# A change to a kernel

A Trainium2 kernel in raw Bass. Each change is traced through the code before it is run; then its result is given, and at the end why.

## The inputs

From the reference program:

~~~python
D_MODEL = 1024
BATCH = 1
SEQ = 256
DEPTH = 2
GRID_W = 64
CTX_LEN = 256
MLA_HEADS = 8
QK_NOPE = 64
QK_ROPE = 32
V_DIM = 64
Q_LORA = 256
KV_LORA = 128
Q_BLOCK = 128
ROPE_BASE = 10000.0
ATTN_SCALE = (QK_NOPE + QK_ROPE) ** -0.5
ATTN_W = MLA_HEADS * V_DIM
POOL_WINDOWS = (2, 4, 8, 16)
POOL_GROUPS = 4
POOL_W = D_MODEL // 2
POOL_GC = POOL_W // POOL_GROUPS
IN_W = Q_LORA + KV_LORA + QK_ROPE + POOL_W
IN_SPLITS = (Q_LORA, Q_LORA + KV_LORA, Q_LORA + KV_LORA + QK_ROPE)
MIX_W = ATTN_W + POOL_W
FNET_GROUPS = 4
FNET_GC = D_MODEL // FNET_GROUPS
D_FF_DENSE = 2816
N_EXPERTS = 8
TOP_K = 2
D_FF_EXPERT = 3584
N_EVEN = (DEPTH + 1) // 2
N_ODD = DEPTH // 2
EPS = 1e-6
kernel_name = "hybrid_mla_pool_fnet_moe_prefix_dit"
_drawn_inputs = setup_inputs
def setup_inputs(seed: int = 0) -> dict:
    key = jax.random.key(seed)
    ks = iter(jax.random.split(key, 32))
    D = D_MODEL
    HQ = MLA_HEADS * (QK_NOPE + QK_ROPE)
    HKV = MLA_HEADS * (QK_NOPE + V_DIM)
    def nrm(shape, scale):
        return jax.random.normal(next(ks), shape, jnp.float32) * scale
    return {
        "x": nrm((BATCH, SEQ, D), 1.0),
        "c": nrm((BATCH, D), 1.0),
        "ctx": nrm((BATCH, CTX_LEN, D), 1.0),
        "c_ctx": nrm((D,), 1.0),
        "ada_w": nrm((DEPTH, D, 6 * D), 0.5 * D ** -0.5),
        "ada_b": nrm((DEPTH, 6 * D), 0.02),
        "norm_mix_g": 1.0 + nrm((DEPTH, D), 0.02),
        "norm_ffn_g": 1.0 + nrm((DEPTH, D), 0.02),
        "mix_in_w": nrm((N_EVEN, D, IN_W), D ** -0.5),
        "cq_norm_g": 1.0 + nrm((N_EVEN, Q_LORA), 0.02),
        "ckv_norm_g": 1.0 + nrm((N_EVEN, KV_LORA), 0.02),
        "w_uq": nrm((N_EVEN, Q_LORA, HQ), Q_LORA ** -0.5),
        "w_ukv": nrm((N_EVEN, KV_LORA, HKV), KV_LORA ** -0.5),
        "pool_w": nrm((N_EVEN, POOL_GROUPS, POOL_GC, POOL_GC), POOL_GC ** -0.5),
        "pool_scale": 1.0 + nrm((N_EVEN, POOL_W), 0.02),
        "mix_out_w": nrm((N_EVEN, MIX_W, D), MIX_W ** -0.5),
        "ffn_w1": nrm((N_EVEN, D, D_FF_DENSE), D ** -0.5),
        "ffn_w3": nrm((N_EVEN, D, D_FF_DENSE), D ** -0.5),
        "ffn_w2": nrm((N_EVEN, D_FF_DENSE, D), D_FF_DENSE ** -0.5),
        "fnet_out_w": nrm((N_ODD, D, D), D ** -0.5),
        "router_w": nrm((N_ODD, D, N_EXPERTS), D ** -0.5),
        "moe_w1": nrm((N_ODD, N_EXPERTS, D, D_FF_EXPERT), D ** -0.5),
        "moe_w3": nrm((N_ODD, N_EXPERTS, D, D_FF_EXPERT), D ** -0.5),
        "moe_w2": nrm((N_ODD, N_EXPERTS, D_FF_EXPERT, D), D_FF_EXPERT ** -0.5),
        "final_g": 1.0 + nrm((D,), 0.02),
    }
def setup_inputs(seed=0):
    import zlib
    import numpy as np
    out = dict(_drawn_inputs(seed))
    spreads = {}
    factors = {'ctx': 4.238,
     'norm_mix_g': 6.921,
     'norm_ffn_g': 4.216,
     'cq_norm_g': 8.0,
     'ckv_norm_g': 8.0,
     'pool_scale': 6.458,
     'final_g': 2.851}
    for name, (base, spread) in spreads.items():
        noise = np.random.default_rng([zlib.crc32(name.encode()), seed]).standard_normal(out[name].shape)
        drawn = base * np.exp(spread * noise) if base else spread * noise
        out[name] = __import__('jax').numpy.asarray(drawn.astype(out[name].dtype))
    for name, factor in factors.items():
        out[name] = (out[name] * factor).astype(out[name].dtype)
    return out
~~~

## The kernel

This version passes the check below. Parts that the changes do not touch are left out, as marked.

~~~python
import math
from contextlib import ExitStack
import numpy as np
import concourse.bass as bass
from concourse import mybir
F32 = mybir.dt.float32
F32R = mybir.dt.float32r
I32 = mybir.dt.int32
ALU = mybir.AluOpType
ACT = mybir.ActivationFunctionType
AX_X = mybir.AxisListType.X
P = 128
D = 1024
KD = D // P
T = 256
TC = 256
TA = T + TC
GRID_W = 64
HEADS, NOPE, ROPE, VD = 8, 64, 32, 64
QK = NOPE + ROPE
Q_LORA, KV_LORA = 256, 128
# ... lines 22 to 27 stand in the diff
BLOCK = 4 * P
BLOCKS = F_EXPERT // BLOCK
SCALE = float(QK) ** -0.5
EPS = 1e-6
CAP = 96
QUAD = 32
TRIPLES = CAP // QUAD
GROUP = 4
# ... lines 36 to 39 left out
PIECE = 2048
RING = 14 * PIECE
# ... lines 42 to 48 left out
MIXER_BUFFERS = {"mixin": 3, "mixout": 4, "fnet": 3}
# ... lines 50 to 61 left out
for _name, _n in (("ident", P), ("mean", P), ("before", P), ("rot", QK), ("iota8", EXPERTS),
                  ("slot_of", 2 * P), ("edge", NG * 2 * PAD), ("first_slot", MAX_ROUNDS + 1), ("eps", 1)):
# ... lines 64 to 71 left out
def expert_pieces():
    order = []
    for pair in range(3):
        order += [(w, 2 * pair + d, half) for half in range(2) for w in ("w1", "w3") for d in range(2)]
        if pair:
            order += [("w2", 2 * (pair - 1) + d, half) for d in range(2) for half in range(2)]
    order += [(w, 6, half) for half in range(2) for w in ("w1", "w3")]
    order += [("w2", 4 + d, half) for d in range(2) for half in range(2)]
    return order + [("w2", 6, half) for half in range(2)]
DENSE = dense_pieces()
EXPERT = expert_pieces()
assert BLOCKS == 7
# ... lines 84 to 96 left out
def constants():
    con = np.zeros((P, CONS), np.float32)
    def put(name, a):
        con[:a.shape[0], CON[name][0]:CON[name][1]] = a
    put("ident", np.eye(P))
    put("mean", np.full((P, P), 1.0 / D))
    put("before", np.triu(np.ones((P, P)), 1))
    rot = np.zeros((QK, QK))
    half = ROPE // 4
    for b in (NOPE, NOPE + ROPE // 2):
        for j in range(half):
            rot[b + half + j, b + j] = -1.0
            rot[b + j, b + half + j] = 1.0
    put("rot", rot)
    put("iota8", np.tile(np.arange(EXPERTS), (P, 1)))
    slots = np.concatenate([QUAD * g + np.arange(QUAD) for rows in Y_ROWS for g in rows])
    put("slot_of", np.tile(slots, (P, 1)))
    put("first_slot", np.tile(1.0 + CAP * np.arange(MAX_ROUNDS + 1), (P, 1)))
    put("eps", np.full((P, 1), EPS))
    t = np.arange(T)
    inv = (1.0 / (np.float32(10000.0) ** (np.arange(0, ROPE // 2, 2, dtype=np.float32) / np.float32(ROPE // 2))))
    inv = inv.astype(np.float32)
    angle = np.zeros((ROPE, T), np.float32)
    for b, position in ((0, t // GRID_W), (ROPE // 2, t % GRID_W)):
        a = inv[:, None] * position.astype(np.float32)[None, :]
        angle[b:b + half] = a
        angle[b + half:b + 2 * half] = a
    rope = np.concatenate([np.cos(angle), np.sin(angle)], axis=1).astype(np.float32)
    edge = np.ones((NG, 2, PAD))
    for g, w in enumerate(WINDOWS):
        count = np.clip(t - w // 2 + w, 0, T) - np.clip(t - w // 2, 0, T)
        edge[g] = w / np.stack([count[:PAD], count[-PAD:]])
# ... lines 129 to 135 stand in the diff
    dft = np.concatenate([chan, row], axis=1).astype(np.float32)
    return con, rope, dft
def build(nc, vec_d, con_d, rope_d, x_d, ctx_d, ada_d, mixa_d, mixb_d, attn_d, mixout_d, ffn_d,
          dft_d, fnet_d, router_d, moe_d, out_d):
    ctx = ExitStack()
    with ctx:
        def sb(name, cols, dt=F32):
            return ctx.enter_context(nc.sbuf_tensor(name, [P, cols], dt))
        def sem(name):
            return ctx.enter_context(nc.semaphore(name))
        ring_at = -(-nc.sbuf_base // 32) * 32
        ring = sb("ring", RING + 2 * PIECE)
        sb("split_end", 5 * PIECE)
        tail = nc.alloc_sbuf_tensor_at("tail", [P, 2816], F32, offset=ring_at + 4 * (RING + 11520))
        split = nc.alloc_sbuf_tensor_at("split", [P, 7 * PIECE], F32R, offset=ring_at + 4 * RING)
        xT = sb("xT", KD * T)
        con = sb("con", CONS)
        vec = sb("vec", VECS)
        ada = sb("ada", 2 * 96)
        moda = sb("moda", 5 * KD)
        rstd = sb("rstd", TA)
# ... lines 157 to 163 stand in the diff
            n = int(np.prod(dims))
            v = t[:, at:at + n]
            if len(dims) == 2:
                return v.rearrange("p (a b) -> p a b", a=dims[0])
            if len(dims) == 3:
                return v.rearrange("p (a b c) -> p a b c", a=dims[0], b=dims[1])
            return v
        def C(name):
            return con[:, CON[name][0]:CON[name][1]]
# ... lines 173 to 188 left out
        pool0 = view(ring, scratch + 12288, NG, PADDED)
        pool_w = view(ring, scratch + 13376, NG, P)
        pool1 = view(ring, scratch + 4096, NG, PADDED)
        pool2 = view(ring, scratch + 4096 + NG * PADDED, NG, PADDED)
# ... lines 193 to 200 left out
        assert scratch + 16384 == RING
# ... lines 202 to 210 left out
        gate_e = view(moe, 0, TRIPLES, 2 * P)
        logits_e = moe[0:EXPERTS, 0:T]
        hiddenT = [view(moe, (n + 1) * TRIPLES * 2 * P, TRIPLES, 2 * P) for n in range(2)]
        assert TABLE == 32 and NG * PADDED == 1088
        slot_gate = small[:, 26:28]
        token_root = small[:, 240:242]
        dense_parts = split[:, 0:2 * SPLITS_DENSE * PIECE].rearrange(
            "p (q n w) -> p q n w", q=SPLITS_DENSE, n=2)
        high_d, low_d = dense_parts[:, :, 0, :], dense_parts[:, :, 1, :]
        h_parts = view(split, 4 * PIECE, 2, KD, T)
# ... lines 221 to 228 stand in the diff
        pick_group = view(split, 4 * PIECE + 2 * D + 2 * T, 2, GROUP * CAP)
        h_tok = [view(split, 2 * PIECE + n * 2 * D, 2, D) for n in range(2)]
        def plain(ap):
            return ap.bitcast(F32)
        vec_in, con_in, x_in, ctx_in = sem("vec_in"), sem("con_in"), sem("x_in"), sem("ctx_in")
        pool_in = sem("pool_in")
        attn_in, rope_in, router_in = sem("attn_in"), sem("rope_in"), sem("router_in")
# ... lines 236 to 265 left out
        mixer_high, mixer_low, mixer_used = sem("mixer_high"), sem("mixer_low"), sem("mixer_used")
        spec_ready, spec_high, spec_low = sem("spec_ready"), sem("spec_high"), sem("spec_low")
        rows_high, rows_low = sem("rows_high"), sem("rows_low")
        four_ready, four_high, four_low = sem("four_ready"), sem("four_high"), sem("four_low")
# ... lines 270 to 285 left out
        def add(name, src, cols):
            first_unit.setdefault(name, len(units))
            units.append((src, cols))
        def add_ada(part):
            for u in range(4):
                add(f"ada{part}_{u}", ada_d[part // PARTS, 4 * (part % PARTS) + u], UNIT)
# ... lines 292 to 294 left out
        for part in (1, 2):
            add_ada(part)
# ... lines 297 to 302 left out
        for n in range(2):
            add("fnet", fnet_d[n], KD * 512)
# ... lines 305 to 315 left out
        assert unit_slot(len(units) - 1) == unit_slot(first_unit["fnet"] + 1)
# ... lines 317 to 325 left out
        EARLY = {first_unit["ffn8"]: ((1, 0),), first_unit["ffn10"]: ((3, 3),), first_unit["ffn16"]: ((4, 2), (4, 3)),
                 first_unit["fnet"] + 1: ((4, 1),)}
        HALVES_AFTER = {first_unit[f"ffn{n}"]: [h for h in (2 * n - 5, 2 * n - 4) if 0 <= h < HALVES] for n in range(2, DENSE_UNITS)}
        assert sum(len(hs) for hs in HALVES_AFTER.values()) == HALVES
        MIXER = {"mixin": [(first_unit[name], k, cols) for name, cols in (("mixa", 512), ("mixb", 416))
                           for k in range(0, KD, 2)]}
        for name in ("mixout", "fnet"):
            MIXER[name] = [(first_unit[name] + n, k, 512) for n in range(2) for k in range(0, KD, 2)]
        MIXER_AT = {"mixin": 8192, "mixout": 0, "fnet": 4096}
        mixer_pieces, first_piece = [], {}
        for name, pieces in MIXER.items():
            first_piece[name] = len(mixer_pieces)
            mixer_pieces += [(u, k, cols, MIXER_AT[name] + 2048 * (n % MIXER_BUFFERS[name]))
                             for n, (u, k, cols) in enumerate(pieces)]
        def mixer_source(m):
            u, k, cols, _ = mixer_pieces[m]
            return view(ring, unit_slot(u) * UNIT + k * cols, 2 * cols)
        def mixer_part(m, n):
            _, _, cols, at = mixer_pieces[m]
            return view(split, at + 1024 * n, 2 * cols)
        def half_view(h):
            return view(ring, (10 + h % 2) * PIECE, 4, 512)
        dft_at = unit_slot(first_unit["dft"]) * UNIT
        dft_rows = view(ring, dft_at + 4 * GC, 2, 2, T)
# ... lines 350 to 354 left out
        CHAN_BANKS, ROW_BANKS = (4, 5, 6, 7), (2, 3, 0, 1)
        RUNS = [(part, (0, 1, 2, 3), 6, 7) for part in range(PARTS)]
        SUM_BANKS = (2, 3, 2)
        RUN_OF = {(part, u): n for n, (part, us, _, _) in enumerate(RUNS) for u in us}
# ... lines 359 to 370 left out
        def _(sp):
            def unit_load(n):
                src, cols = units[n]
# ... lines 374 to 376 left out
                sp.dma_start(ring[:, s * UNIT:s * UNIT + cols], src).then_inc(unit_in[s], 16)
# ... lines 378 to 405 left out
            sp.dma_start(view(ring, scratch + 13376, NG * P), attn_d[:, 2560:]).then_inc(pool_in, 16)
# ... lines 407 to 488 left out
        def _(act):
# ... lines 490 to 497 left out
            def mixer_highs(name, lo=0, hi=None):
                for m in range(first_piece[name] + lo, first_piece[name] + (len(MIXER[name]) if hi is None else hi)):
                    if m - first_piece[name] >= MIXER_BUFFERS[name]:
                        act.wait_ge(mixer_used, m - MIXER_BUFFERS[name] + 1)
                    unit_wait(act, mixer_pieces[m][0])
                    nc.scalar.activation(mixer_part(m, 0), mixer_source(m), ACT.Copy).then_inc(mixer_high, 1)
# ... lines 504 to 508 left out
            def shifts(done, target, halves):
                for k in range(KD):
                    for n, (lo, shift) in enumerate(halves):
                        act.wait_ge(scaled, done + k * len(halves) + n + 1)
                        nc.scalar.activation(target[:, k, lo:lo + T], target[:, k, lo:lo + T], ACT.Identity,
                                             bias=shift(k)).then_inc(h_ready, 1)
            def adac(layer, part, k, who=0):
                at = 96 * layer + 2 * (KD * part + k) + who
# ... lines 517 to 521 left out
            for k in range(KD):
# ... lines 523 to 526 left out
                if k % 2:
                    mixer_highs("mixin", k // 2, k // 2 + 1)
            mixer_highs("mixin", 4, 7)
            act.wait_ge(pads_zero, 2)
            for n in range(2):
# ... lines 532 to 535 left out
                nc.scalar.activation(pool0[:, 2 * n:2 * n + 2, PAD:PAD + T],
                                     bank[1 + n][:, :].rearrange("p (a b) -> p a b", a=2), ACT.Copy).then_inc(mixa_taken, 1)
            mixer_highs("mixin", 7)
# ... lines 539 to 546 left out
            for n, (kind, p) in enumerate(PREP):
# ... lines 548 to 551 left out
                if kind == "q":
                    nc.scalar.activation(queries[0:QK, 2 * p:2 * p + 2, :],
                                         b[0:QK, :].rearrange("p (a b) -> p a b", a=2), ACT.Copy).then_inc(prep_act, 1)
                elif kind == "k":
                    nc.scalar.activation(keys[0:NOPE, 2 * p, :], b[0:NOPE, :], ACT.Copy)
                    nc.scalar.activation(keys[0:NOPE, 2 * p + 1, :], b[NOPE:P, :], ACT.Copy).then_inc(prep_act, 1)
                else:
                    if p == 0:
                        act.wait_ge(pooled, NG)
                    nc.scalar.activation(values[:, p, :], b[:, :], ACT.Copy).then_inc(prep_act, 1)
                if (kind, p) == ("q", 3):
                    act.wait_ge(kr_roped, 1)
                    for hd in range(HEADS):
                        nc.scalar.activation(keys[NOPE:QK, hd, :], krT[NOPE:QK, :], ACT.Copy).then_inc(kr_spread, 1)
            act.wait_ge(pooled, NG)
            def turn_probs(n):
# ... lines 568 to 571 left out
                nc.scalar.activation(probsT[:, hd % 2, :, q * P:(q + 1) * P],
                                     bank[3 + n % 2][:, :].rearrange("p (a b) -> p a b", a=4), ACT.Copy).then_inc(probsT_taken, 1)
# ... lines 574 to 583 left out
            mixer_highs("mixout", 0, MIXER_BUFFERS["mixout"])
            for g in range(NG):
                act.wait_ge(pool_ready, g // 2 + 1)
                nc.scalar.activation(mixed[0][:, NG + g, :], bank[3 + g // 2][:, (g % 2) * T:(g % 2) * T + T], ACT.Copy,
                                     scale=V("pool_scale")[:, g:g + 1]).then_inc(pool_high, 1)
            mixer_highs("mixout", MIXER_BUFFERS["mixout"])
            unit_wait(act, first_unit["ffn0"])
            act.wait_ge(mixer_used, first_piece["mixout"] + 5)
            nc.scalar.activation(high_d[:, 0, :], piece_view(0), ACT.Copy).then_inc(high_ready, 1)
# ... lines 593 to 605 left out
            for q in range(1, len(DENSE)):
# ... lines 607 to 610 left out
                nc.scalar.activation(high_d[:, q % SPLITS_DENSE, :], piece_view(q), ACT.Copy).then_inc(high_ready, 1)
# ... lines 612 to 618 left out
                if done >= 0 and DENSE[done][0] == "w3":
                    g = DENSE[done][1]
                    act.wait_ge(hidden_ready, g + 1)
                    if g >= 2:
                        act.wait_ge(used, DENSE.index(("w2", g - 2)) + 1)
                    nc.scalar.activation(hidden_parts[g % 2][:, 0], hidden_tmp, ACT.Copy).then_inc(hidden_high, 1)
            nc.scalar.activation(small[:, 242:243], C("eps"), ACT.Sqrt)
            squares(KD)
            root(2, per_token(2), token_root)
# ... lines 628 to 642 stand in the diff
            shifts(3 * KD, h, [(0, lambda k: adac(1, 3, k))])
            act.wait_ge(logits_ready, 1)
            nc.scalar.activation(logits_e, bank[4][0:EXPERTS, 0:T], ACT.Copy).then_inc(logits_taken, 1)
            for f in range(4):
                act.wait_ge(tok_ready, f + 1)
                nc.scalar.activation(h_tok[0][:, f // 2, (f % 2) * 512:(f % 2) * 512 + 512], bank[f][:, :], ACT.Copy).then_inc(tok_taken, 1)
            act.wait_ge(gap_ready, 1)
            nc.scalar.activation(small[:, 66:68], small[:, 64:66], ACT.Exp).then_inc(odds_ready, 1)
            def take_gathered(group):
                for k in range(0, KD, 2):
                    act.wait_ge(gathered, KD * group + (k + 1))
                    nc.scalar.activation(x_group[:, k, :], bank[5 + k % 3][:, 0:GROUP * CAP], ACT.Copy).then_inc(x_first, 1)
            def take_y(i, step):
                act.wait_ge(e_used, STEPS * i + step)
                for n in range(2):
                    nc.scalar.activation(y_parts[0][:, n * 512:(n + 1) * 512], bank[3 + n][:, :], ACT.Copy,
                                         scale=slot_gate[:, n:n + 1]).then_inc(y_high[n], 1)
            def gates(i, phase, first):
                n = P if phase == 3 else 2 * P
                act.wait_ge(e_used, STEPS * i + STEP_OF["up", phase, 1] + (first and phase == 0))
                for g in range(TRIPLES):
                    if not (first and phase == 0):
                        act.wait_ge(e_turned, PHASES * TRIPLES * i + TRIPLES * (phase - 1) + g + 1)
                    nc.scalar.activation(gate_e[:, g, 0:n], bank[g][:, 0:n], ACT.Silu).then_inc(e_gate, 1)
            def expert(i, first):
# ... lines 668 to 672 left out
                nc.scalar.activation(slot_gate, bank[6][:, 510:512], ACT.Copy)
                nc.scalar.activation(spread, bank[7][:, :].rearrange("p (a b) -> p a b", a=2), ACT.Copy).then_inc(spread_taken, 1)
# ... lines 675 to 690 left out
        def _(dve):
# ... lines 692 to 696 left out
            def rest(source, parts):
                return nc.vector.tensor_tensor(parts[1], source, plain(parts[0]), ALU.subtract)
            def mixer_lows(name, lo=0, hi=None):
                for m in range(first_piece[name] + lo, first_piece[name] + (len(MIXER[name]) if hi is None else hi)):
                    dve.wait_ge(mixer_high, m + 1)
                    nc.vector.tensor_tensor(mixer_part(m, 1), mixer_source(m), plain(mixer_part(m, 0)),
                                            ALU.subtract).then_inc(mixer_low, 1)
                    u = mixer_pieces[m][0]
                    if m + 1 == len(mixer_pieces) or mixer_pieces[m + 1][0] != u:
                        dve.wait_ge(mixer_low, m + 1)
                        dve.sem_inc(unit_free[unit_slot(u)], 1)
            def modulation(slot, name, lo, layer, part, who=0):
                at = 96 * layer + 2 * KD * part + who
# ... lines 710 to 719 left out
            def take_ada(run):
                dve.wait_ge(ada_ready, run + 1)
                part, us, _, b = RUNS[run]
                at, n = 96 * (part // PARTS) + 32 * (part % PARTS) + 8 * us[0], 8 * len(us)
# ... lines 724 to 772 left out
            def add_projected(name, banks, layer, part):
                for k in range(KD):
                    if name and k % 4 == 0:
                        dve.wait_ge(proj_ready, 2 * (name == "fnet") + k // 4 + 1)
# ... lines 777 to 783 left out
                    at = 96 * layer + 2 * (KD * part + k)
# ... lines 785 to 800 left out
            for k in range(KD):
# ... lines 802 to 806 left out
                rest(h_plain[:, k, :], [p[:, k, :] for p in h_in]).then_inc(in_low, 1)
                if k % 2:
                    mixer_lows("mixin", k // 2, k // 2 + 1)
            mixer_lows("mixin", 4)
# ... lines 811 to 826 left out
            def roped(target, turned, tmp, cols):
                r = slice(NOPE, QK)
                cos, sin = rope[r, 0, :], rope[r, 1, :]
                for c in range(cols):
                    last = nc.vector.tensor_tensor(tmp[r, c * T:(c + 1) * T], turned[r, c * T:(c + 1) * T], sin, ALU.mult)
                for c in range(cols):
                    last = nc.vector.tensor_tensor(target(c), target(c), cos, ALU.mult)
                link(last)
                for c in range(cols):
# ... lines 836 to 851 left out
            def attended(hd):
                dve.wait_ge(pv_ready, hd + 1)
                if hd == 0:
                    dve.wait_ge(pooled, NG)
# ... lines 856 to 858 left out
                rest(bank[5][lo:lo + VD, 0:T], parts).then_inc(pv_taken, 1)
# ... lines 860 to 879 left out
            for g in range(NG):
                dve.wait_ge(pool_high, 2 * (g // 2) + 2)
                nc.vector.scalar_tensor_tensor(out=mixed[1][:, NG + g, :], in0=bank[3 + g // 2][:, (g % 2) * T:(g % 2) * T + T],
                                               scalar=V("pool_scale")[:, g:g + 1], in1=plain(mixed[0][:, NG + g, :]),
                                               op0=ALU.mult, op1=ALU.subtract).then_inc(pool_taken, 1)
            mixer_lows("mixout")
# ... lines 886 to 916 left out
                    nc.vector.tensor_tensor(hidden_parts[g % 2][:, 1], hidden_tmp, plain(hidden_parts[g % 2][:, 0]),
                                            ALU.subtract).then_inc(hidden_low, 1)
                if 0 <= q - HALF_LAG < HALVES:
                    add_half(q - HALF_LAG)
                if q in (13, 21, 29):
                    take_sums((q - 13) // 8)
            add_projected(None, FFN_BANKS, 0, 5)
# ... lines 924 to 938 stand in the diff
            dve.wait_ge(logits_turned, 1)
            def cols(at, n):
                return small[:, at:at + n]
            def eights(at):
                return cols(at, 16).rearrange("p (a b) -> p a b", a=2)
            def one(at):
                return cols(at, 2).rearrange("p (a b) -> p a b", a=2)
# ... lines 946 to 963 left out
            nc.vector.tensor_tensor(cols(64, 2), top2[:, :, 0], top1[:, :, 0], ALU.subtract).then_inc(gap_ready, 1)
# ... lines 965 to 967 left out
            full, more = cols(200, 1), cols(201, MAX_ROUNDS - 1)
# ... lines 969 to 974 left out
            def gates():
# ... lines 976 to 986 left out
                for r in range(1, MAX_ROUNDS):
                    link(nc.vector.tensor_scalar(cols(200 + r, 1), full, CAP * r + 0.5, None, ALU.is_gt))
                link(nc.vector.tensor_reduce(cols(210, 1), more, AX_X, ALU.add))
                link(nc.vector.tensor_scalar(cols(211, 1), cols(210, 1), float(EXPERTS // GROUP), float(EXPERTS // GROUP),
                                             ALU.mult, ALU.add))
                link(nc.vector.tensor_scalar(cols(212, 1), cols(210, 1), 1.0, None, ALU.add))
                link(nc.vector.tensor_scalar(cols(213, 1), cols(210, 1), float(STEPS * EXPERTS), float(STEPS * EXPERTS - FOURS),
                                             ALU.mult, ALU.add))
                link(nc.vector.tensor_copy(loops[:, :], cols(211, 3)))
# ... lines 996 to 1008 left out
            def token_lows():
                for f in (0, 2, 1, 3):
                    dve.wait_ge(tok_taken, f + 1)
                    half = slice((f % 2) * 512, (f % 2) * 512 + 512)
                    nc.vector.tensor_tensor(h_tok[1][:, f // 2, half], bank[f][:, :], plain(h_tok[0][:, f // 2, half]),
# ... lines 1014 to 1018 left out
            def take_y(done):
                for n in range(2):
                    dve.wait_ge(y_high[n], done)
                    half = slice(n * 512, (n + 1) * 512)
                    nc.vector.scalar_tensor_tensor(out=y_parts[1][:, half], in0=bank[3 + n][:, :], scalar=slot_gate[:, n:n + 1],
                                                   in1=plain(y_parts[0][:, half]), op0=ALU.mult,
# ... lines 1025 to 1035 left out
            def hidden(i, phase):
                n = P if phase == 3 else 2 * P
                before = PHASES * TRIPLES * i + TRIPLES * phase
                for g in range(TRIPLES):
# ... lines 1040 to 1042 left out
                for g in range(TRIPLES):
# ... lines 1044 to 1086 left out
        def _(pe):
            mm = nc.tensor.matmul
            def unit(n, cols):
                s = unit_slot(n)
                return view(ring, s * UNIT, KD, cols)
            def ada_unit(part, u):
                n, run = first_unit[f"ada{part}_{u}"], RUN_OF[part, u]
# ... lines 1094 to 1097 left out
                for k in range(KD):
                    for j in range(4):
                        last = mm(bank[RUNS[run][2]][32 * j:32 * j + 32, u * P:(u + 1) * P], cond[:, k, :],
# ... lines 1101 to 1114 left out
            def keep_warm(n, b):
                for _ in range(n):
                    mm(bank[b][:, 0:T], C("ident"), con[:, 0:T], start=True, stop=True)
            def sum_up(u):
# ... lines 1119 to 1122 left out
                for j in range(4):
                    last = mm(bank[SUM_BANKS[r]][:, 4 * n + j:4 * n + j + 1], ada_sum[:, u % 2, j * P:(j + 1) * P],
# ... lines 1125 to 1129 left out
            def mean(stage, before, source, b, lo=0, hi=KD):
                for k in range(lo, hi):
                    pe.wait_ge(squared, before + k + 1)
                    for t in range(2):
                        last = mm(bank[b][:, t * P:(t + 1) * P], source[:, k, t * P:(t + 1) * P], C("mean"),
# ... lines 1135 to 1137 left out
            def spread_root(stage, b):
                pe.wait_ge(token_ready, stage)
                for t in range(2):
                    last = mm(bank[b][:, T + t * P:T + (t + 1) * P], token_root[:, t:t + 1].to_broadcast([P, P]), C("ident"),
                              start=(t == 0), stop=(t == 1), skip_group_check=True)
                last.then_inc(rstd_spread, 1)
            def project(name, source, banks, stage, before, b):
                for m in range(first_piece[name], first_piece[name] + len(MIXER[name])):
                    u, k0, cols, _ = mixer_pieces[m]
# ... lines 1147 to 1152 stand in the diff
                            if left == 1:
                                pe.wait_ge(mixer_low, m + 1)
                            for j in columns:
                                c = 4 * n + j
                                for k in range(2):
                                    last = mm(bank[banks[c // 2]][:, (c % 2) * T:(c % 2) * T + T],
                                              parts[left][:, k, j * P:(j + 1) * P], source[right][:, k0 + k, :],
                                              start=((left, right) == PRODUCTS[0] and k0 + k == 0 and c % 2 == 0),
                                              stop=((left, right) == PRODUCTS[-1] and k0 + k == KD - 1), skip_group_check=True)
                        if closing and columns[0] == 0:
# ... lines 1163 to 1170 left out
            for k in range(KD):
                last = mm(bank[0][:, :], C("mean"), square[:, k, :], start=(k == 0), stop=(k == KD - 1))
# ... lines 1173 to 1176 left out
            for m in range(len(MIXER["mixin"])):
                u, k0, cols, _ = mixer_pieces[m]
                parts = [mixer_part(m, part).rearrange("p (a b) -> p a b", a=2) for part in range(2)]
# ... lines 1180 to 1185 left out
                for left, right in PRODUCTS:
                    if left == 1:
                        pe.wait_ge(mixer_low, m + 1)
                    elif m < 4:
                        pe.wait_ge(in_low if right else in_high, k0 + 2)
                    for j, (out, lo, hi, n, opens) in enumerate(outs):
                        for k in range(2):
                            last = mm(out, parts[left][:, k, lo:hi], h_in[right][:, k0 + k, 0:n],
                                      start=((left, right) == PRODUCTS[0] and k0 + k == 0 and opens),
                                      stop=((left, right) == PRODUCTS[-1] and k0 + k == KD - 1), skip_group_check=True)
                        if m == 3 and j == 1 and (left, right) == PRODUCTS[-1]:
# ... lines 1197 to 1199 left out
            for k in range(2):
                last = mm(bank[0][:, 0:T], C("mean"), lora_sq[:, 0, k * T:(k + 1) * T], start=(k == 0), stop=(k == 1))
            last.then_inc(lora_mean, 1)
            pe.wait_ge(mixa_taken, 2)
            mm(bank[1][:, :], C("mean"), lora_sq[:, 1, :], start=True, stop=True).then_inc(lora_mean, 1)
# ... lines 1205 to 1208 left out
            for n, (kind, p) in enumerate(PREP):
# ... lines 1210 to 1212 left out
                if kind == "kr":
                    pe.wait_ge(lora_root, 1)
                    last = mm(b[0:QK, 0:T], C("rot")[0:QK, :], krT[0:QK, 0:T], start=True, stop=True)
                elif kind == "q":
# ... lines 1217 to 1219 left out
                    for j in range(2):
                        hd = 2 * p + j
                        for k in range(2):
                            last = mm(b[0:QK, j * T:(j + 1) * T], w_uq[:, k, hd * QK:(hd + 1) * QK], cqT[:, k, :],
                                      start=(k == 0), stop=(k == 1))
                elif kind == "k":
                    if p == 0:
                        pe.wait_ge(lora_ready, 3)
                    last = mm(b[:, :], w_ukv[:, 0, p * P:(p + 1) * P], ckvT, start=True, stop=True)
                elif kind == "rot":
                    pe.wait_ge(prep_act, p + 1)
                    last = mm(b[0:QK, :], C("rot")[0:QK, :], queries[0:QK, 2 * p:2 * p + 2, :], start=True, stop=True)
                else:
                    last = mm(b[:, :], ckvT[:, p * P:(p + 1) * P], w_ukv[:, 1, :], start=True, stop=True)
# ... lines 1234 to 1239 left out
            def turn(n):
# ... lines 1241 to 1247 left out
            def attend(hd):
# ... lines 1249 to 1252 left out
                for kt in range(4):
                    last = mm(bank[5][lo:lo + VD, 0:T], values[:, kt, hd * VD:(hd + 1) * VD], probsT[:, hd % 2, kt, :],
                              start=(kt == 0), stop=(kt == 3))
                last.then_inc(pv_ready, 1)
            for n, (hd, q) in enumerate(ITEMS):
                if n >= 3:
                    pe.wait_ge(exp_ready, n - 2)
                mm(bank[n % 3][:, :], queries[0:QK, hd, q * P:(q + 1) * P], keys[0:QK, hd, :],
                   start=True, stop=True).then_inc(scores_ready, 1)
                if n >= 2:
                    turn(n - 2)
# ... lines 1264 to 1271 left out
            for n in range(len(ITEMS) - 2, len(ITEMS)):
                turn(n)
            attend(HEADS - 2)
            attend(HEADS - 1)
            pe.wait_ge(pooled, NG)
            pe.wait_ge(pool_in, 16)
            pe.wait_ge(probsT_taken, len(ITEMS))
            for g, wnd in enumerate(WINDOWS):
                src = pool0[:, g, PAD:PAD + T]
                last = mm(bank[3 + g // 2][:, (g % 2) * T:(g % 2) * T + T], pool_w[:, g, :], src, start=True, stop=True)
                if g % 2:
                    last.then_inc(pool_ready, 1)
            pe.wait_ge(pool_taken, NG)
# ... lines 1285 to 1288 left out
            for q, (kind, g) in enumerate(DENSE):
# ... lines 1290 to 1297 left out
                if q == len(DENSE) - 1:
                    pe.wait_ge(low_ready, q + 1)
                    for pair in range(4):
                        for n, (w, right) in enumerate(((high, 0), (high, 1), (low, 0))):
                            w = w.rearrange("p (a b) -> p a b", a=2)
                            for j in range(2):
                                for k in (2 * pair, 2 * pair + 1):
                                    last = mm(bank[FFN_BANKS[pair]][:, (k % 2) * T:(k % 2) * T + T], w[:, j, k * P:(k + 1) * P],
                                              hidden_parts[g % 2][:, right, j, :], start=False,
# ... lines 1307 to 1312 left out
                for n, (w, right) in enumerate(parts):
                    if n == (1 if q == 0 else 2):
                        pe.wait_ge(low_ready, q + 1)
                    if kind == "w2":
                        w = w.rearrange("p (a b) -> p a b", a=2)
                        for j in range(2):
                            for k in range(KD):
                                last = mm(bank[FFN_BANKS[k // 2]][:, (k % 2) * T:(k % 2) * T + T], w[:, j, k * P:(k + 1) * P],
                                          hidden_parts[g % 2][:, right, j, :],
                                          start=(g == 0 and n == 0 and j == 0 and k % 2 == 0),
                                          stop=False, skip_group_check=True)
                    else:
                        w = w.rearrange("p (a b) -> p a b", a=KD)
                        for j in range(2):
                            for k in range(KD):
                                if q == 0 and n != 1 and j == 0:
                                    pe.wait_ge(h_low if right else h_high, k + 1)
                                last = mm(bank[kind == "w3"][:, j * T:(j + 1) * T],
                                          w[:, k, j * P:(j + 1) * P], h_parts[:, right, k, :],
# ... lines 1332 to 1334 left out
                u = (q - HALF_LAG - 2) // 2
                if q % 2 == HALF_LAG % 2 and 0 <= u < HALVES // 2:
                    sum_up(u)
            mean(2, 2 + KD, square_l, 2, 4)
            spread_root(2, 2)
            keep_warm(3, 3)
            u = first_unit["dft"]
            unit_wait(pe, u)
# ... lines 1343 to 1373 stand in the diff
            pe.wait_ge(router_in, 16)
            for k in range(KD):
                pe.wait_ge(h_ready, KD + k + 1)
                last = mm(bank[4][0:EXPERTS, 0:T], router[:, k, :], h[:, k, :], start=(k == 0), stop=(k == KD - 1))
            last.then_inc(logits_ready, 1)
            pe.wait_ge(logits_taken, 1)
            for t in range(2):
                last = nc.tensor.transpose(bank[4][:, T + 8 * t:T + 8 * t + 8], logits_e[:, t * P:(t + 1) * P],
# ... lines 1382 to 1393 left out
            mm(bank[5][:, 0:16], C("before"), mask, start=True, stop=False)
            mm(bank[5][:, 8:16], C("mean"), all0, start=False, stop=True).then_inc(rank_ready, 1)
            mm(bank[4][:, 0:8], C("mean"), all0, start=True, stop=False)
            mm(bank[4][:, 0:8], C("mean"), all1, start=False, stop=True).then_inc(counts_ready, 1)
            def gather(group):
                pe.wait_ge(group_picked, group + 1)
                for k in range(KD):
# ... lines 1401 to 1403 left out
                    for n in range(2):
                        if isinstance(group, int) and n == 1 and k % 4 == 0:
                            pe.wait_ge(tok_low, k // 2 + 2)
                        for t in range(2):
                            last = mm(bank[5 + k % 3][:, 0:GROUP * CAP], h_tok[n][:, t, k * P:(k + 1) * P], pick_group[:, t, :],
                                      start=(n == 0 and t == 0), stop=(n == 1 and t == 1))
                    last.then_inc(gathered, 1)
            def combine(done, pair):
                pe.wait_ge(y_low[pair // 2], done)
                for k in (2 * pair, 2 * pair + 1):
                    for n in range(2):
                        last = mm(bank[5 + pair % 3][:, (k % 2) * T:(k % 2) * T + T],
# ... lines 1416 to 1419 left out
            def up(i, j, phase, half, first):
                step = STEP_OF["up", phase, half] + (first and phase == 0)
# ... lines 1422 to 1425 left out
                for k in range(4):
                    for g in range(TRIPLES):
                        if half == 0 and k == 0 and not (first and phase == 0):
                            pe.wait_ge(e_hidden, PHASES * TRIPLES * i + TRIPLES * (phase - 1) + g + 1)
                        for c in range(4):
                            last = mm(bank[g][c * QUAD:(c + 1) * QUAD, 0:count * P],
                                      x_group[:, 4 * half + k, j * CAP + g * QUAD:j * CAP + (g + 1) * QUAD], source[:, :, k, :, c, :],
                                      start=(half == 0 and k == 0), stop=(half == 1 and k == 3), skip_group_check=True)
                last.then_inc(e_used, 1)
            def down(phase, turned, i, step):
                pe.wait_ge(e_turned, turned)
                for at in range(2 if phase == 3 else 4):
                    landed_wait(i, step, at)
                    source = landed(step, at).rearrange("p (j n) -> p j n", j=2)
                    for m, (j, n, g, c, opens) in enumerate(DOWN):
                        blk = 2 * at + j
                        last = mm(bank[3 + n][c * QUAD:(c + 1) * QUAD, :],
# ... lines 1443 to 1447 left out
            def spreads(i):
                pe.wait_ge(pick_ready, i + 1)
                for n in range(2):
                    for t in range(2):
                        mm(bank[6][:, 510 + n:511 + n], pick[:, n, t, :], gate_at[:, t, bass.ds(i, 1)],
# ... lines 1453 to 1457 left out
            def expert(i, j, first, group):
# ... lines 1459 to 1466 left out
                if not first:
                    down(3, PHASES * TRIPLES * i, i, STEP_LAST)
# ... lines 1469 to 1479 left out
                down(0, PHASES * TRIPLES * i + 3, i, STEP_OF["down", 0])
# ... lines 1481 to 1486 left out
                down(1, PHASES * TRIPLES * i + 6, i, STEP_OF["down", 1])
                up(i, j, 3, 0, first)
                up(i, j, 3, 1, first)
                down(2, PHASES * TRIPLES * i + 9, i, STEP_OF["down", 2])
# ... lines 1491 to 1504 left out
            down(3, PHASES * TRIPLES * turns, turns, 0)
# ... lines 1506 to 1514 left out
def kernel(**inputs):
    import concourse.bacc as _bacc
    from concourse.bass_utils import run_bass_kernel_spmd as _run
    a = {k: np.asarray(v) for k, v in inputs.items()}
    def chunks(v):
        return v.reshape(-1, P).T
    def rows(w, cols):
        return w.reshape(KD, P, -1, cols).transpose(2, 1, 0, 3).reshape(-1, P, KD * cols)
    def dense(w1, w3, w2):
        of = {"w1": rows(w1, PAIR), "w3": rows(w3, PAIR),
              "w2": w2.reshape(GROUPS, 2, P, D).transpose(0, 2, 1, 3).reshape(GROUPS, P, PIECE)}
        pieces = [of[w][g] for w, g in DENSE] + [np.zeros((P, PIECE), np.float32)] * (len(DENSE) % 2)
        return np.stack(pieces).reshape(DENSE_UNITS, 2, P, PIECE).transpose(0, 2, 1, 3).reshape(DENSE_UNITS, P, UNIT)
    def expert(w1, w3, w2):
        of = {"w1": w1.reshape(2, 4, P, BLOCKS, BLOCK).transpose(3, 0, 2, 1, 4).reshape(BLOCKS, 2, P, PIECE),
              "w3": w3.reshape(2, 4, P, BLOCKS, BLOCK).transpose(3, 0, 2, 1, 4).reshape(BLOCKS, 2, P, PIECE),
              "w2": w2.reshape(BLOCKS, 2, 2, P, D).transpose(0, 1, 3, 2, 4).reshape(BLOCKS, 2, P, PIECE)}
        return np.stack([of[w][b, n] for w, b, n in EXPERT])
    con, rope, dft = constants()
    vec = np.concatenate([
# ... lines 1535 to 1537 left out
        np.stack([chunks(a["c"][0]), chunks(a["c_ctx"])], axis=2).reshape(P, 2 * KD)], axis=1)
    w_in = a["mix_in_w"][0]
    low = Q_LORA + KV_LORA + ROPE
    ukv = a["w_ukv"][0].reshape(KV_LORA, HEADS, 2, VD).transpose(0, 2, 1, 3).reshape(KV_LORA, -1)
    attn = np.concatenate([
        a["w_uq"][0].reshape(2, P, -1).transpose(1, 0, 2).reshape(P, -1), ukv,
        a["pool_w"][0].transpose(1, 0, 2).reshape(P, -1)], axis=1)
    arrays = {
        "vec": vec, "con": con, "rope": rope,
        "x": a["x"][0].T.reshape(KD, P, T).transpose(1, 0, 2).reshape(P, -1),
        "ctx": a["ctx"][0].T.reshape(KD, P, TC).transpose(1, 0, 2),
        "ada": np.stack([rows(a["ada_w"][i], 512) for i in range(2)]),
# ... lines 1550 to 1552 left out
        "dft": dft, "fnet": rows(a["fnet_out_w"][0], 512),
        "router": a["router_w"][0].reshape(KD, P, EXPERTS).transpose(1, 0, 2).reshape(P, -1),
        "moe": np.stack([expert(a["moe_w1"][0, e], a["moe_w3"][0, e], a["moe_w2"][0, e]) for e in range(EXPERTS)]),
# ... lines 1556 to 1558 left out
    for name, v in arrays.items():
        v = np.ascontiguousarray(v)
# ... lines 1561 to 1566 left out
    return out.reshape(P, KD, T).transpose(2, 1, 0).reshape(1, T, D)
~~~

## The check

Each version is built for the chip and then run in the instruction-level simulator with its race detector on. The run must end, and the outputs must be finite and agree with the reference within bounds. A version can fail by a data race, a semaphore race, a deadlock, NaN or inf, wrong values, a read of memory that it has not written, or a refusal by the build. The simulator fills memory that was never written with NaN and refuses most reads of bytes that still belong to an earlier tile.

## Change 1, to the kernel above

~~~diff
--- before.py
+++ after.py
@@ -22,6 +22,7 @@
 WINDOWS = (2, 4, 8, 16)
 NG = 4
 GC = D // NG
+HALF_GC = GC // 2 + 1
 F_DENSE, F_EXPERT, EXPERTS = 2816, 3584, 8
 PAIR = 2 * P
 GROUPS = F_DENSE // PAIR
@@ -129,7 +130,10 @@
     put("edge", np.tile(edge.reshape(1, -1), (P, 1)))
     c = np.arange(GC)
     a = 2.0 * np.pi * ((c[:, None] * c[None, :]) % GC) / GC
-    chan = np.concatenate([np.cos(a), np.sin(a)], axis=1).reshape(2, P, 2 * GC).transpose(1, 0, 2).reshape(P, -1)
+    half = np.concatenate([np.cos(a)[:, 0:HALF_GC], np.sin(a)[:, 0:HALF_GC]], axis=1)
+    chan = np.zeros((GC, 2 * GC))
+    chan[:, 0:2 * HALF_GC] = half
+    chan = chan.reshape(2, P, 2 * GC).transpose(1, 0, 2).reshape(P, -1)
     a = 2.0 * np.pi * ((t[:, None] * t[None, :]) % T) / T
     norm = 1.0 / math.sqrt(T * GC)
     row = np.stack([np.cos(a) * norm, -np.sin(a) * norm]).reshape(2, 2, P, T).transpose(2, 0, 1, 3).reshape(P, -1)
@@ -157,7 +161,9 @@
         small = sb("small", 244)
         loops = sb("loops", 3, I32)
         condp = sb("condp", KD * 32)
+        work_at = -(-nc.sbuf_base // 32) * 32
         work = sb("work", 3520)
+        rows_r = nc.alloc_sbuf_tensor_at("rows_r", [P, 2 * 4 * (T + 1)], F32R, offset=work_at)
         moe = sb("moe", 3 * TRIPLES * 2 * P)
         bank = [ctx.enter_context(nc.psum_tensor(f"bank{b}", [P, 512], F32)) for b in range(8)]
         def view(t, at, *dims):
@@ -221,8 +227,9 @@
         hidden_parts = [view(split, 6 * PIECE + n * 2 * 2 * T, 2, 2, T) for n in range(2)]
         h_in = [view(split, n * 4096, KD, TA) for n in range(2)]
         mixed = [view(split, 8192 + n * KD * T, KD, T) for n in range(2)]
-        spectrum = [view(split, n * 4096, 2, NG, 2 * GC) for n in range(2)]
-        rows_parts = [view(split, 8192 + n * 4 * T, 2, 2, T) for n in range(2)]
+        spectrum = [view(split, n * 4096, 2 * NG, 2, GC) for n in range(2)]
+        half_of = [bank[b][:, 0:2 * HALF_GC].rearrange("p (a b) -> p a b", a=2) for b in range(4, 8)]
+        rows_parts = [view(rows_r, n * 4 * (T + 1), 2, 2, T + 1) for n in range(2)]
         fourier = [view(split, 10240 + n * KD * T, KD, T) for n in range(2)]
         y_parts = [view(split, 4 * PIECE + n * D, D) for n in range(2)]
         spread = view(split, 4 * PIECE + 2 * D, 2, T)
@@ -628,15 +635,19 @@
             act.wait_ge(ada_taken, 4)
             shifts(2 * KD, h, [(0, lambda k: adac(1, 0, k))])
             unit_wait(act, first_unit["dft"])
-            nc.scalar.activation(rows_parts[0], dft_rows, ACT.Copy).then_inc(rows_high, 1)
+            nc.scalar.activation(rows_parts[0][:, :, :, 0:T], dft_rows, ACT.Copy)
+            nc.scalar.activation(rows_parts[0][:, :, :, T:T + 1], dft_rows[:, :, :, 0:1], ACT.Copy).then_inc(rows_high, 1)
             for f in range(8):
                 act.wait_ge(spec_ready, f + 1)
-                nc.scalar.activation(spectrum[0][:, f // NG, f % NG, :], bank[CHAN_BANKS[f % 4]][:, :], ACT.Copy).then_inc(spec_high, 1)
+                halves, into = half_of[f % 4], spectrum[0][:, f % 2 * NG + f // 2, :, :]
+                nc.scalar.activation(into[:, :, 0:P], halves[:, :, 0:P], ACT.Copy)
+                nc.scalar.activation(into[:, :, P:GC], halves[:, :, 1:HALF_GC][:, :, ::-1], ACT.Copy).then_inc(spec_high, 1)
+            mixer_highs("fnet", 0, 2)
             for f in range(4):
                 act.wait_ge(four_ready, f + 1)
                 nc.scalar.activation(fourier[0][:, 2 * f:2 * f + 2, :],
                                      bank[ROW_BANKS[f]][:, :].rearrange("p (a b) -> p a b", a=2), ACT.Copy).then_inc(four_high, 1)
-            mixer_highs("fnet")
+            mixer_highs("fnet", 2)
             squares(2 * KD)
             root(3, per_token(0), token_root)
             act.wait_ge(ada_taken, 5)
@@ -924,15 +935,19 @@
             reciprocal(2)
             scale(x, h, 3, 2)
             dve.wait_ge(rows_high, 1)
-            rest(dft_rows, rows_parts).then_inc(rows_low, 1)
+            rest(dft_rows, [p[:, :, :, 0:T] for p in rows_parts])
+            rest(dft_rows[:, :, :, 0:1], [p[:, :, :, T:T + 1] for p in rows_parts]).then_inc(rows_low, 1)
             for f in range(8):
                 dve.wait_ge(spec_high, f + 1)
-                rest(bank[CHAN_BANKS[f % 4]][:, :], [p[:, f // NG, f % NG, :] for p in spectrum]).then_inc(spec_low, 1)
+                halves, into = half_of[f % 4], [p[:, f % 2 * NG + f // 2, :, :] for p in spectrum]
+                rest(halves[:, :, 0:P], [p[:, :, 0:P] for p in into])
+                rest(halves[:, :, 1:HALF_GC][:, :, ::-1], [p[:, :, P:GC] for p in into]).then_inc(spec_low, 1)
+            mixer_lows("fnet", 0, 2)
             for f in range(4):
                 dve.wait_ge(four_high, f + 1)
                 rest(bank[ROW_BANKS[f]][:, :].rearrange("p (a b) -> p a b", a=2),
                      [p[:, 2 * f:2 * f + 2, :] for p in fourier]).then_inc(four_low, 1)
-            mixer_lows("fnet")
+            mixer_lows("fnet", 2)
             add_projected("fnet", FNET_BANKS, 1, 2)
             reciprocal(3)
             scale(x, h, 4, 0)
@@ -1147,6 +1162,8 @@
                     n = u - first_unit[name]
                     parts = [mixer_part(m, part).rearrange("p (a b) -> p a b", a=2) for part in range(2)]
                     pe.wait_ge(mixer_high, m + 1)
+                    if name == "fnet" and n == 0:
+                        pe.wait_ge(four_low, k0 // 2 + 1)
                     closing = k0 == KD - 2
                     for columns in ((0, 1), (2, 3)) if closing else ((0, 1, 2, 3),):
                         for left, right in PRODUCTS:
@@ -1343,31 +1360,32 @@
             chan = view(ring, unit_slot(u) * UNIT, 2, 2 * GC)
             pe.wait_ge(mean_ready, 3)
             for f in range(8):
-                t, g = f // NG, f % NG
+                g, t = f // 2, f % 2
                 if f >= 4:
                     pe.wait_ge(spec_low, f - 3)
-                else:
+                if t == 0:
                     pe.wait_ge(h_ready, 2 * g + 2)
                 for k in range(2):
-                    last = mm(bank[CHAN_BANKS[f % 4]][:, :], h[:, 2 * g + k, t * P:(t + 1) * P], chan[:, k, :],
-                              start=(k == 0), stop=(k == 1))
+                    last = mm(bank[CHAN_BANKS[f % 4]][:, 0:2 * HALF_GC], h[:, 2 * g + k, t * P:(t + 1) * P],
+                              chan[:, k, 0:2 * HALF_GC], start=(k == 0), stop=(k == 1))
                 last.then_inc(spec_ready, 1)
-            pe.wait_ge(spec_low, 8)
             pe.wait_ge(rows_low, 1)
             pe.sem_inc(unit_free[unit_slot(u)], 1)
             for c in range(KD):
                 n = 0
+                g, mirrored = c // 2, c % 2
+                if not mirrored:
+                    pe.wait_ge(spec_low, 2 * g + 2)
                 for part in range(2):
                     for t in range(2):
-                        at = part * GC + (c % 2) * P
                         for left, right in PRODUCTS:
-                            last = mm(bank[ROW_BANKS[c // 2]][:, (c % 2) * T:(c % 2) * T + T],
-                                      spectrum[left][:, t, c // 2, at:at + P], rows_parts[right][:, part, t, :],
+                            columns, turn = spectrum[left][:, t * NG + g, part, mirrored * P:mirrored * P + P], rows_parts[right][:, part, t, :]
+                            turn = turn[:, 1:T + 1][:, ::-1] if mirrored and part else turn[:, 0:T]
+                            last = mm(bank[ROW_BANKS[g]][:, mirrored * T:mirrored * T + T], columns, turn,
                                       start=(n == 0), stop=(n == 11))
                             n += 1
-                if c % 2:
+                if mirrored:
                     last.then_inc(four_ready, 1)
-            pe.wait_ge(four_low, 4)
             project("fnet", fourier, FNET_BANKS, 3, 2 + 2 * KD, 0)
             spread_root(3, 0)
             keep_warm(4, 7)
~~~

### Trace

1. The hunks, in order.
   - `HALF_GC = 256 // 2 + 1 = 129`.
   - Constants: `chan` keeps 129 cosine and 129 sine columns, zeros after column 258, same total shape.
   - `rows_r`: an F32R alias at `work_at`, 2056 columns.
   - Views: `spectrum` reshaped to (8, 2, 256); `half_of` on banks 4-7; `rows_parts` moved from `split` 8192 to `rows_r`, rows of 257.
   - ACT: the rows copy is split in two; each spectrum copy becomes a direct part and a reversed part; `mixer_highs("fnet", 0, 2)` moves before the `four_ready` loop.
   - DVE: the same for the low parts; `mixer_lows("fnet", 0, 2)` moves before its four loop.
   - `project`: a `four_low` wait per piece of unit 0 is added.
   - PE: f now means g = f // 2, t = f % 2; 258-column products; a `spec_low` wait per g; mirrored operands; `spec_low 8` before the loop and `four_low 4` after it are removed.

2. Is the mirror arithmetic right? Column j < 128 of a spectrum half holds frequency j. Column 128 + j takes `halves[1:129]` reversed, so it holds frequency 128 - j. For output channel 128 + j, cos at 128 + j equals cos at 128 - j, and sin changes sign. For the sine part, `turn[:, 1:T + 1][:, ::-1]` gives column k the element T - k. The stored value is -sin, and -sin(t(T - k)) = +sin(tk), which supplies the sign. For k = 0 it reads index 256, the added copy of column 0, which is 0. Values agree at j = 0 and j = 127 too (frequencies 128 and 1).

3. Are the indices consistent? The writer uses `f % 2 * NG + f // 2`: f = 0 gives 0, f = 3 gives 5, f = 7 gives 7. The reader uses `t * NG + g`: t = 1, g = 1 gives 5. They match. f = 3 needs `h_ready` for g = 1, taken at f = 2. The bank is f % 4 on both sides, and 258 fp32 columns are 1032 bytes, inside one 2 KiB bank.

4. Is `rows_r` fully written, and does it fit? 2 * 4 * 257 = 2056 columns lie within 3520. Columns 0..255 and 256 of every row are written high by ACT and low by DVE before `rows_low`, which PE awaits. The increment rides on the second of two instructions on an engine; the Trainium skill states ScalarE and VectorE queues are strict FIFO. What else occupies `work` during this phase stands in omitted lines, so that part stays undecided.

5. Are the reversed operands legal? The PSUM reads by ACT and DVE step by -1 at 4-byte offsets, and the one tensor input of `rest` from PSUM is `halves`; the other is in SBUF. Partitions still come from dim 0. The Trainium skill gives no ban on a step of -1 in a moving operand. No refusal follows from the printed lines.

6. Semaphore counts for the rows. g = 0 waits `spec_low 2`, covering f = 0 and 1; g = 1 waits 4; g = 3 waits 8. Each covers both t of its group. `four_ready` rises once per g, to 4. ACT waits for 1..4, and DVE for `four_high` 1..4. `unit_free` for dft is raised after `rows_low` and after DVE's lows for f = 3; channel products issued earlier on PE may still be running only as PE order allows, and that increment sits in the same place in program order apart from the removed `spec_low 8`. The first suspect that remains is whether a dft refill may overwrite `chan` before f = 7 finishes; it depends on who uses that slot next, in omitted lines.

7. Do waits in the new project order close a cycle? ACT does pieces 0 and 1 after spectrum f = 7, with no `mixer_used` wait since 0 and 1 are below 3. It then does the four loop, piece 2 freely, and piece 3 after `mixer_used` counts piece 0. PE piece 0 needs `mixer_high`, `four_low 1`, `mixer_low`. DVE does lows 0 and 1, then the four loop. Row products need only spectrum and rows. No cycle appears.

8. Where do the early pieces land? `MIXER_AT["fnet"] = 4096`, and buffers step by 2048 modulo 3:
   - piece 0: high 4096..5120, low 5120..6144;
   - piece 1: high 6144..7168, low 7168..8192;
   - piece 2: 8192..10240.

   The views of `spectrum` are `view(split, n * 4096, 2 * NG, 2, GC)`, 8 * 512 = 4096 columns each. So `spectrum[0]` is `split` 0..4096 and `spectrum[1]` is 4096..8192. `MIXER_AT` is not in the diff. Vacating the old `rows_parts` freed only 8192..10240, which is piece 2's place, not that of pieces 0 and 1.

9. Question: does anything order those writes after PE's reads of `spectrum[1]`? The reads are the row products with `left` = 1, for c = 0..7. In the old order ACT reached `mixer_highs("fnet")` after `four_ready` 4, raised by the last row product. Now ACT issues piece 0 right after its f = 7 copy. The waits before it are `spec_ready 8` and `unit_wait` on the fnet unit. `spec_ready 8` is raised by channel products, issued before the first row product. The unit wait counts a DMA into the ring; even if that load used the dft slot, its free is raised before the row loop. Neither follows any row product.

10. By hand: piece 0 high covers spectrum low indices 0 and 1, that is t = 0, g = 0 and g = 1, read by PE at c = 0..3. At ACT's `spec_high 8`, DVE has yet to do low f = 7, which itself gates PE's g = 3. PE may be at c = 0 or c = 1, still reading 4096..4608. Piece 1 high covers indices 4 and 5, t = 1 of g = 0 and 1. DVE writes for f = 0..3 are ordered before, through `spec_low 4` and `spec_ready 8`, so the write-write part closes for indices 0, 1, 4 and 5; the read part does not.

11. DVE's low halves: piece 0 low at 5120..6144 covers t = 0, g = 2 and 3; piece 1 low at 7168..8192 covers t = 1. `mixer_lows` waits only `mixer_high`. DVE follows its own f = 7 in program order, but PE cannot even begin c = 6 until `spec_low 8`, and nothing makes DVE await it. These bytes may be replaced by weight remainders before PE reads them.

12. Removing `four_low 4`: `project` replaces it by `four_low` 1..4 for pieces 0..3, matching `fourier` chunks 2f and 2f + 1. Whether `FNET_BANKS` overlaps `ROW_BANKS` is in omitted lines.

13. Weighing: the mirror, indices and counts hold. Steps 8 to 11 leave PE reads of `split` 4096..8192 unordered with ACT and DVE writes of the first two fnet pieces. No semaphore joins them on any schedule, so the race detector should report it before the values are compared; the values would likely be wrong as well. The forecast is a data race in SBUF.

Verdict before the run: it fails with a data race (chance of passing: 4 in 100).

### Result

The version failed with a data race.

~~~text
RaceCondition: Single-core race (core 0)
WRITE(split_50) without proper synchronization with prior op READ(split_50) which is PE instruction #2630, but this WRITE is only synchronized with PE instructions through #2627.
Prior Instruction I-6748 :  PE Matmult out=[dt.float32@bank2_set:[[512, 128], [1, 256]]] in=[dt.float32r@rows_r_51_set:[[2056, 128], [1, 256]], dt.float32r@split_50_set+4096:[[14336, 128], [1, 128]]] start_tensor_calc=False stop_tensor_calc=False tile_size=(128, 128) tile_position=(0, 0) 
Current Instruction I-1392 : ACT Activation wait:S[unit_in1]>=192 out=[dt.float32r@split_50_set+4096:[[14336, 128], [1, 1024]]] in=[dt.float32@ring_set+4096:[[32768, 128], [1, 1024]], 0, 1, 0] func=ActivationFunctionType.Copy  update:S[mixer_high]++1
~~~

## Trying a fix

Steps 8 to 10: ACT I-1392 writes fnet piece 0 at `split` 4096, while PE #2630 (I-6748) reads `spectrum[1]` there; the write is ordered only through #2627. Piece 0 must take 8192, the freed 2048 columns; piece 1 finds no free place and must follow `four_ready` 4.

~~~diff
--- before.py
+++ after.py
@@ -343,5 +343,5 @@
         for name, pieces in MIXER.items():
             first_piece[name] = len(mixer_pieces)
-            mixer_pieces += [(u, k, cols, MIXER_AT[name] + 2048 * (n % MIXER_BUFFERS[name]))
+            mixer_pieces += [(u, k, cols, MIXER_AT[name] + 2048 * ((n + 2 * (name == "fnet")) % MIXER_BUFFERS[name]))
                              for n, (u, k, cols) in enumerate(pieces)]
         def mixer_source(m):
@@ -643,10 +643,10 @@
                 nc.scalar.activation(into[:, :, 0:P], halves[:, :, 0:P], ACT.Copy)
                 nc.scalar.activation(into[:, :, P:GC], halves[:, :, 1:HALF_GC][:, :, ::-1], ACT.Copy).then_inc(spec_high, 1)
-            mixer_highs("fnet", 0, 2)
+            mixer_highs("fnet", 0, 1)
             for f in range(4):
                 act.wait_ge(four_ready, f + 1)
                 nc.scalar.activation(fourier[0][:, 2 * f:2 * f + 2, :],
                                      bank[ROW_BANKS[f]][:, :].rearrange("p (a b) -> p a b", a=2), ACT.Copy).then_inc(four_high, 1)
-            mixer_highs("fnet", 2)
+            mixer_highs("fnet", 1)
             squares(2 * KD)
             root(3, per_token(0), token_root)
@@ -943,10 +943,10 @@
                 rest(halves[:, :, 0:P], [p[:, :, 0:P] for p in into])
                 rest(halves[:, :, 1:HALF_GC][:, :, ::-1], [p[:, :, P:GC] for p in into]).then_inc(spec_low, 1)
-            mixer_lows("fnet", 0, 2)
+            mixer_lows("fnet", 0, 1)
             for f in range(4):
                 dve.wait_ge(four_high, f + 1)
                 rest(bank[ROW_BANKS[f]][:, :].rearrange("p (a b) -> p a b", a=2),
                      [p[:, 2 * f:2 * f + 2, :] for p in fourier]).then_inc(four_low, 1)
-            mixer_lows("fnet", 2)
+            mixer_lows("fnet", 1)
             add_projected("fnet", FNET_BANKS, 1, 2)
             reciprocal(3)
~~~

Piece 0 lands at 8192..10240, between `spectrum` and `fourier`. Pieces 1 and 2 take 4096 and 6144 after `four_ready` 4, hence after every row product. The rotation keeps a period of three, so each `mixer_used` wait still names the same place's last user, and no count changes. The remaining risk is likely in left-out lines: `FNET_BANKS` against `ROW_BANKS` after the removed `four_low` 4, and other users of `work`. These weigh less than the closed race. Chance of passing: 86 in 100.

The patched version passed the check.

The run confirms that the patch cures the fault, in the simulator only; the patched version was not run on a chip. It gives up the early copy of piece 1, which again follows `four_ready` 4; piece 0 stays early. "piece 1 finds no free place" is true of `split` only; whether storage outside it was free at that time rests on left-out lines. The risks named for `FNET_BANKS` and `work` rest on left-out lines.

## Why change 1 failed

The deciding rule is the race detector's: a write needs a semaphore path from every earlier read of the same bytes by another engine. Before the change, the whole of `mixer_highs("fnet")` stood after the loop that ends with `four_ready` 4, and that wait covered the same addresses. The Trainium skill's architecture page calls unsynchronised concurrent access to one memory a real hazard, so wrong data is possible on a chip too (not run).

The trace in hindsight. The forecast rested on the real cause; steps 8 and 9 decided it, and step 10 names the range in which the reported read lies.

Step 11's overlap is gone from the patched version: the low part of piece 0 lies at 9216..10240, beyond `spectrum`, and the other lows wait for highs issued after `four_ready` 4. Steps 4, 6 and 12 left other users of `work`, the dft slot and `FNET_BANKS` open on omitted lines. The patched version leaves those lines unchanged and passes, so the simulator found no fault there. For a chip, the early `unit_free` increment of step 6 stays open.

To carry over. When a staging copy is moved ahead of a loop whose waits used to precede it, compute the copy's destination columns and check that the waits or explicit drains left before it, taken together, order it after every earlier read and write of those columns.
